# A change to a kernel

A Trainium2 kernel in Tile for eight cores. Each change is traced through the code before it is run; then its result is given, and at the end why.

## The inputs

From the reference program:

~~~python
D_MODEL = 1024
BATCH = 1
SEQ = 256
DEPTH = 1
CHUNK = 64
Q_BLOCK = 128
EPS = 1e-6
D_ATTN = D_MODEL // 2
HEAD_DIM = 64
N_HEADS = D_ATTN // HEAD_DIM
N_IDX_HEADS = 4
IDX_DIM = 64
TOPK_MAX = 256
D_POOL = D_MODEL // 2
POOL_WINDOWS = (2, 4, 8, 16)
N_POOL_GROUPS = len(POOL_WINDOWS)
POOL_GROUP_DIM = D_POOL // N_POOL_GROUPS
N_BRANCH = 2
N_EXPERTS = 32
TOP_K_EXPERTS = 4
D_EXPERT = D_MODEL
SWIGLU_LIMIT = 7.0
SWIGLU_ALPHA = 1.702
_WIDTHS = (D_ATTN, D_ATTN, D_ATTN, N_IDX_HEADS * IDX_DIM, IDX_DIM, N_IDX_HEADS, D_POOL, N_BRANCH * D_MODEL)
D_IN_PROJ = sum(_WIDTHS)
SPLIT_OFFSETS = tuple(int(v) for v in np.cumsum(_WIDTHS)[:-1])
kernel_name = "hybrid_dsa_pool_moe_block"
_drawn_inputs = setup_float32
def setup_float32(seed: int = 0) -> dict:
    key = jax.random.key(0)
    ks = jax.random.split(key, 20)
    f32 = jnp.float32
    nrm = lambda k, shape, s: jax.random.normal(k, shape, f32) * s
    return {
        "x": nrm(ks[0], (BATCH, SEQ, D_MODEL), 1.0),
        "attn_norm_g": 1.0 + nrm(ks[1], (DEPTH, D_MODEL), 0.05),
        "w_in": nrm(ks[2], (DEPTH, D_MODEL, D_IN_PROJ), D_MODEL ** -0.5),
        "q_norm_g": 1.0 + nrm(ks[3], (DEPTH, HEAD_DIM), 0.05),
        "k_norm_g": 1.0 + nrm(ks[4], (DEPTH, HEAD_DIM), 0.05),
        "pool_w": nrm(ks[5], (DEPTH, N_POOL_GROUPS, POOL_GROUP_DIM, POOL_GROUP_DIM), POOL_GROUP_DIM ** -0.5),
        "pool_b": nrm(ks[6], (DEPTH, D_POOL), 0.02),
        "pool_scale": 1.0 + nrm(ks[7], (DEPTH, D_POOL), 0.05),
        "w_branch_attn": nrm(ks[8], (DEPTH, D_ATTN, D_MODEL), D_ATTN ** -0.5),
        "w_branch_pool": nrm(ks[9], (DEPTH, D_POOL, D_MODEL), D_POOL ** -0.5),
        "w_out": nrm(ks[10], (DEPTH, D_MODEL, D_MODEL), D_MODEL ** -0.5),
        "ffn_norm_g": 1.0 + nrm(ks[11], (DEPTH, D_MODEL), 0.05),
        "router_w": nrm(ks[12], (DEPTH, D_MODEL, N_EXPERTS), D_MODEL ** -0.5),
        "router_b": nrm(ks[13], (DEPTH, N_EXPERTS), 0.01),
        "expert_w1": nrm(ks[14], (DEPTH, N_EXPERTS, D_MODEL, 2 * D_EXPERT), D_MODEL ** -0.5),
        "expert_b1": nrm(ks[15], (DEPTH, N_EXPERTS, 2 * D_EXPERT), 0.02),
        "expert_w2": nrm(ks[16], (DEPTH, N_EXPERTS, D_EXPERT, D_MODEL), D_EXPERT ** -0.5),
        "expert_b2": nrm(ks[17], (DEPTH, N_EXPERTS, D_MODEL), 0.02),
    }
def setup_float32(seed=0):
    import zlib
    import numpy as np
    out = dict(_drawn_inputs(seed))
    spreads = {}
    factors = {'q_norm_g': 4.13, 'k_norm_g': 3.072, 'expert_b1': 5.503, 'expert_b2': 6.362}
    for name, (base, spread) in spreads.items():
        noise = np.random.default_rng([zlib.crc32(name.encode()), seed]).standard_normal(out[name].shape)
        drawn = base * np.exp(spread * noise) if base else spread * noise
        out[name] = __import__('jax').numpy.asarray(drawn.astype(out[name].dtype))
    for name, factor in factors.items():
        out[name] = (out[name] * factor).astype(out[name].dtype)
    return out
def setup_inputs():
    return {k: jnp.asarray(v).astype(jnp.bfloat16) for k, v in setup_float32(0).items()}
~~~

## The kernel

This version passes the check below.

~~~python
import ml_dtypes
import numpy as np
import concourse.bass as bass
from concourse import mybir
from concourse.kernels.custom_comms.mesh import (
    tile_mesh_allgather_device,
    tile_mesh_alltoall_device,
)
F32 = mybir.dt.float32
BF = mybir.dt.bfloat16
F16 = mybir.dt.float16
ACT = mybir.ActivationFunctionType
ALU = mybir.AluOpType
AX = mybir.AxisListType
GROUPS = [list(range(8))]
EIGHT = ("core_a", "core_b", "hbm")
S = 256
D = 1024
CAP = 64
NEG = -1.0e30
ZAP = -3.0e38
RING = 26
AHEAD = 5
def input_shard_spec():
    return {
        "pool_w": (None, ("core_a", "core_b"), None, "hbm"),
        "pool_b": (None, EIGHT),
        "pool_scale": (None, EIGHT),
        "w_branch_attn": (None, None, EIGHT),
        "w_branch_pool": (None, None, EIGHT),
        "w_out": (None, None, ("core_a", "core_b")),
        "ffn_norm_g": (None, ("core_a", "core_b")),
        "router_w": (None, ("core_a", "core_b"), None),
        "expert_w1": (None, EIGHT, None, None),
        "expert_b1": (None, EIGHT, None),
        "expert_w2": (None, EIGHT, None, None),
        "expert_b2": (None, EIGHT, None),
    }
def _tables():
    t = np.arange(S)
    pool = np.zeros((4, S, S), np.float32)
    for g, w in enumerate((2, 4, 8, 16)):
        lo = np.maximum(t + 1 - w, 0)
        cnt = (t + 1 - lo).astype(np.float32)
        s = t[:, None]
        inside = (s >= lo[None]) & (s <= t[None])
        pool[g] = np.where(inside, 1.0 / cnt[None], 0.0) - np.eye(S, dtype=np.float32)
    adm = np.zeros((8, S), np.float32)
    for c in range(8):
        adm[c, (c // 2 + 1) * 64:] = NEG
    consts = np.zeros((128, 128 + 128 + 64), np.float32)
    consts[:, 0:128] = np.eye(128)
    consts[:, 128:256] = np.triu(np.ones((128, 128)), 1)
    consts[:, 256:320] = np.arange(64)[None]
    hot = np.zeros((5, 2, 4, CAP), np.float32)
    for e in range(4):
        hot[e, 0, e] = 1.0
        hot[e, 1, e] = 2.0
    hot[4, 0] = 1.0
    one = np.concatenate([np.zeros((1, D)), np.ones((1, D))], 1)
    b16 = ml_dtypes.bfloat16
    return pool.astype(np.float16), adm, consts.astype(b16), hot.reshape(5, -1).astype(b16), one.astype(b16)
def kernel(tc, ins, outs):
    nc = tc.nc
    pool_np, adm_np, consts_np, hot_np, one_np = _tables()
    pool_tab = nc.inline_tensor(pool_np, name="pool_tab")
    adm_tab = nc.inline_tensor(adm_np, name="adm_tab")
    const_tab = nc.inline_tensor(consts_np, name="const_tab")
    hot_tab = nc.inline_tensor(hot_np, name="hot_tab")
    one_tab = nc.inline_tensor(one_np, name="one_tab")
    sp_pid = nc.sync.partition_id()
    act_pid = nc.scalar.partition_id()
    dve_pid = nc.vector.partition_id()
    pe_pid = nc.tensor.partition_id()
    with (
        tc.tile_pool(name="ring", bufs=RING) as ring,
        tc.tile_pool(name="big", bufs=8) as bigp,
        tc.tile_pool(name="sb", bufs=1) as sb,
        tc.tile_pool(name="tmp", bufs=1) as tmp,
        tc.tile_pool(name="ps", bufs=7, space=bass.MemoryType.PSUM) as psp,
        tc.tile_pool(name="psw", bufs=1, space=bass.MemoryType.PSUM) as pswp,
        tc.manual_schedule(
            engines={mybir.EngineType.PE, mybir.EngineType.Activation, mybir.EngineType.DVE}
        ),
    ):
        def bank(name):
            return psp.tile([128, 512], F32, name=name, tag="bank")
        def big(shape, dt, name):
            return bigp.tile(shape, dt, name=name, tag="big")
        onesb = sb.tile([128, 384], BF, name="onesb")
        nc.vector.memset(onesb[:], 1.0)
        warm = sb.tile([1, 2], F32, name="warm")
        nc.vector.memset(warm[:], 0.0)
        nc.scalar.activation(warm[:, 1:2], warm[:, 0:1], ACT.Exp)
        pwarm = pswp.tile([128, 512], F32, name="pwarm")
        def keep_warm(n, cols=256):
            for _ in range(n):
                nc.tensor.matmul(
                    pwarm[:, 0:cols], onesb[:, 0:128], onesb[:, 0:cols], start=True, stop=True, skip_group_check=True
                )
        keep_warm(26, 128)
        xs = big([128, 2, D], BF, "xs")
        consts = sb.tile([128, 320], BF, name="consts")
        g1 = sb.tile([128, 8], BF, name="g1")
        nc.sync.dma_start(out=consts[:, 0:128], in_=const_tab[:, 0:128])
        nc.sync.dma_start(out=xs[:, 0, :], in_=ins["x"][0, 0:128, :])
        nc.sync.dma_start(out=xs[:, 1, :], in_=ins["x"][0, 128:256, :])
        nc.sync.dma_start(out=g1[:], in_=ins["attn_norm_g"][0].rearrange("(p k) -> p k", k=8))
        win = ins["w_in"][0].rearrange("(p k) c -> p k c", k=8)
        widx = sb.tile([128, 8, 324], BF, name="widx")
        nc.sync.dma_start(out=widx[:], in_=win[:, :, 1536:1860])
        adm = sb.tile([32, S], F32, name="adm")
        nc.sync.dma_start(out=adm[:], in_=adm_tab[bass.ds(sp_pid, 1), :].to_broadcast([32, S]))
        wqkvu = sb.tile([128, 8, 320], BF, name="wqkvu")
        nc.sync.dma_start(out=wqkvu[:, :, 0:64], in_=win[:, :, bass.ds(sp_pid * 64, 64)])
        nc.sync.dma_start(out=wqkvu[:, :, 64:128], in_=win[:, :, bass.ds(sp_pid * 64 + 512, 64)])
        nc.sync.dma_start(out=wqkvu[:, :, 128:192], in_=win[:, :, bass.ds(sp_pid * 64 + 1024, 64)])
        nc.sync.dma_start(out=wqkvu[:, :, 192:320], in_=win[:, :, bass.ds((sp_pid // 2) * 128 + 1860, 128)])
        ptab = sb.tile([128, 2, S], F16, name="ptab")
        nc.sync.dma_start(
            out=ptab[:],
            in_=pool_tab[bass.ds(sp_pid // 2, 1), :, :].rearrange("o (a p) t -> p (o a) t", p=128),
        )
        small = sb.tile([64, 4], BF, name="small")
        poolw = sb.tile([128, 64], BF, name="poolw")
        nc.sync.dma_start(out=poolw[:], in_=ins["pool_w"][0, 0])
        nc.sync.dma_start(out=consts[:, 128:320], in_=const_tab[:, 128:320])
        nc.gpsimd.dma_start(out=small[:, 0:1], in_=ins["q_norm_g"][0].unsqueeze(1))
        nc.gpsimd.dma_start(out=small[:, 1:2], in_=ins["k_norm_g"][0].unsqueeze(1))
        nc.gpsimd.dma_start(out=small[:, 2:3], in_=ins["pool_b"][0].unsqueeze(1))
        nc.gpsimd.dma_start(out=small[:, 3:4], in_=ins["pool_scale"][0].unsqueeze(1))
        wg = sb.tile([128, 8, 2, 128], BF, name="wg")
        nc.sync.dma_start(out=wg[:, :, 0, :], in_=win[:, :, bass.ds(sp_pid * 128 + 2372, 128)])
        nc.sync.dma_start(out=wg[:, :, 1, :], in_=win[:, :, bass.ds(sp_pid * 128 + 3396, 128)])
        wba = sb.tile([64, 8, 128], BF, name="wba")
        wbp = sb.tile([64, 8, 128], BF, name="wbp")
        nc.sync.dma_start(out=wba[:], in_=ins["w_branch_attn"][0].rearrange("(r p) c -> p r c", p=64))
        nc.sync.dma_start(out=wbp[:], in_=ins["w_branch_pool"][0].rearrange("(r p) c -> p r c", p=64))
        wo = sb.tile([128, 8, 256], BF, name="wo")
        nc.sync.dma_start(out=wo[:], in_=ins["w_out"][0].rearrange("(k p) c -> p k c", p=128))
        xown = sb.tile([128, 256], BF, name="xown")
        sp_half = sp_pid % 2
        nc.sync.dma_start(
            out=xown[:],
            in_=ins["x"][0, bass.ds(sp_half * 128, 128), bass.ds((sp_pid // 2) * 256, 256)],
        )
        rw = sb.tile([128, 2, 32], BF, name="rw")
        nc.gpsimd.dma_start(out=rw[:], in_=ins["router_w"][0].rearrange("(j p) e -> p j e", p=128))
        g2c = sb.tile([128, 2], BF, name="g2c")
        nc.gpsimd.dma_start(out=g2c[:], in_=ins["ffn_norm_g"][0].rearrange("(j p) -> p j", p=128))
        g2r = sb.tile([128, 256], BF, name="g2r")
        nc.gpsimd.dma_start(out=g2r[:], in_=ins["ffn_norm_g"][:, :].to_broadcast([128, 256]))
        rbr = sb.tile([128, 32], BF, name="rbr")
        nc.gpsimd.dma_start(out=rbr[:], in_=ins["router_b"][:, :].to_broadcast([128, 32]))
        b1 = sb.tile([5, 2 * D], BF, name="b1")
        b2 = sb.tile([4, D], BF, name="b2")
        hot = sb.tile([5, 2, 4, CAP], BF, name="hot")
        nc.gpsimd.dma_start(out=b1[0:4, :], in_=ins["expert_b1"][0])
        nc.gpsimd.dma_start(out=b1[4:5, :], in_=one_tab[:, :])
        nc.gpsimd.dma_start(out=b2[0:4, :], in_=ins["expert_b2"][0])
        nc.gpsimd.dma_start(out=hot[:].rearrange("p t e c -> p (t e c)"), in_=hot_tab[:, :])
        w1 = ins["expert_w1"]
        w2 = ins["expert_w2"]
        stages = [("w1", 0), ("w1", 1), ("w1", 2), ("w2", 0), ("w1", 3), ("w2", 1)]
        stream = [(kind, i, k) for kind, i in stages for k in range(8)]
        chunks = {}
        issued = []
        def load_chunk(key):
            kind, e, k = key
            if kind == "w1":
                t = ring.tile([128, 2, D], BF, name="chunk", tag="chunk")
                for j in range(2):
                    track(nc.sync.dma_start(
                        out=t[:, j, :], in_=w1[0, e, k * 128:(k + 1) * 128, j * D:(j + 1) * D]
                    ))
            else:
                t = ring.tile([128, 2, 4, 256], BF, name="chunk", tag="chunk")
                q, h = k // 2, k % 2
                for j in range(2):
                    track(nc.sync.dma_start(
                        out=t[:, j],
                        in_=w2[0, 2 * e + j, h * 512:(h + 1) * 512, q * 256:(q + 1) * 256].rearrange(
                            "(k p) c -> p k c", p=128
                        ),
                    ))
            chunks[key] = t
        def track(i):
            if len(issued) >= AHEAD:
                tc.add_manual_dep(
                    i.ins,
                    issued[-AHEAD].ins.name,
                    mybir.DependencyInfo(mybir.DependencyClass.Sync, mybir.DependencyReason.DATA),
                    reason="keep few weight loads in flight",
                )
            issued.append(i)
        for key in stream[:RING]:
            load_chunk(key)
        identb = consts[:, 0:128]
        tri = consts[:, 128:256]
        iota = consts[:, 256:320]
        identf = sb.tile([128, 128], F32, name="identf")
        ident16 = sb.tile([128, 128], F16, name="ident16")
        onesf = sb.tile([128, 128], F32, name="onesf")
        mhalf = sb.tile([128, 4], F32, name="mhalf")
        nc.gpsimd.memset(mhalf[:], -0.5)
        nc.gpsimd.memset(onesf[:], 1.0)
        g1f = sb.tile([128, 8], F32, name="g1f")
        nc.scalar.copy(g1f[:], g1[:])
        nc.vector.tensor_copy(identf[:], identb)
        hi = big([128, 8, S], BF, "hi")
        lo = big([128, 8, S], BF, "lo")
        ss = sb.tile([128, 2], F32, name="ss")
        junk = tmp.tile([128, D], BF, name="junk", tag="gm")
        pts = []
        for j in range(4):
            pts.append(psp.tile([128, 2, S], BF, name="xT", tag="bank"))
        for a in range(2):
            for k in range(8):
                nc.tensor.transpose(
                    pts[k // 2][:, k % 2, a * 128:(a + 1) * 128],
                    xs[:, a, :].rearrange("p (c k) -> p k c", k=8)[:, k, :],
                    identb,
                )
        for a in range(2):
            nc.vector.scalar_tensor_tensor(
                junk[:], xs[:, a, :], 1.0, xs[:, a, :], op0=ALU.mult, op1=ALU.mult, accum_out=ss[:, a:a + 1]
            )
        msq = sb.tile([128, 2], F32, name="msq")
        rs = sb.tile([128, 2], F32, name="rs")
        nc.vector.tensor_scalar(msq[:], ss[:], 1.0 / D, 1e-6, op0=ALU.mult, op1=ALU.add)
        nc.gpsimd.tensor_tensor(rs[:], msq[:], mhalf[:, 0:2], op=ALU.pow)
        for k in range(8):
            nc.scalar.activation(hi[:, k, :], pts[k // 2][:, k % 2, :], ACT.Copy, scale=g1f[:, k:k + 1])
        own = sb.tile([128, 2, 8, 32], BF, name="own")
        nc.scalar.copy(own[:, 0], hi[:, :, bass.ds(act_pid * 32, 32)])
        diag = tmp.tile([128, 2, 128], F32, name="diag", tag="dg")
        for k in range(8):
            nc.vector.scalar_tensor_tensor(
                lo[:, k, :], pts[k // 2][:, k % 2, :], g1f[:, k:k + 1], hi[:, k, :], op0=ALU.mult, op1=ALU.subtract
            )
        nc.vector.tensor_copy(own[:, 1], lo[:, :, bass.ds(dve_pid * 32, 32)])
        for a in range(2):
            nc.vector.tensor_scalar(diag[:, a, :], identf[:], rs[:, a:a + 1], None, op0=ALU.mult)
        pik = bank("pik")
        n = 0
        for k in range(8):
            for hl in (hi, lo):
                for c in range(2):
                    nc.tensor.matmul(
                        pik[c * 64:(c + 1) * 64, 0:S], widx[:, k, 256:320], hl[:, k, :], start=n == 0, stop=n == 15,
                        skip_group_check=True,
                    )
                n += 1
            keep_warm(1, 128)
        piq = bank("piq")
        for t in range(2):
            n = 0
            for j in range(2):
                for k in range(8):
                    nc.tensor.matmul(
                        piq[:, t * 32:(t + 1) * 32], widx[:, k, t * 128:(t + 1) * 128], own[:, j, k, :],
                        start=n == 0, stop=n == 15,
                    )
                    n += 1
        piw = bank("piw")
        n = 0
        for j in range(2):
            for k in range(8):
                nc.tensor.matmul(
                    piw[0:32, 0:4], own[:, j, k, :], widx[:, k, 320:324], start=n == 0, stop=n == 15
                )
                n += 1
        ik = sb.tile([128, S], F32, name="ik")
        nc.scalar.copy(ik[:], pik[:, 0:S])
        iq = sb.tile([128, 2, 32], F32, name="iq")
        nc.vector.tensor_copy(iq[:].rearrange("p a c -> p (a c)"), piq[:, 0:64])
        iw = sb.tile([32, 4], F32, name="iw")
        nc.vector.tensor_copy(iw[:], piw[0:32, 0:4])
        pb = bank("rsb")
        nc.tensor.matmul(pb[:, 0:S], onesf[:], diag[:].rearrange("p a c -> p (a c)"), start=True, stop=True)
        rsb = sb.tile([128, S], F32, name="rsb_s")
        relu = big([32, 4, S], F32, "relu")
        pd = [bank("pd0"), bank("pd1")]
        for t in range(2):
            for r in range(2):
                nc.tensor.matmul(
                    pd[r][0:32, t * S:(t + 1) * S], iq[r * 64:(r + 1) * 64, t, :], ik[r * 64:(r + 1) * 64, :],
                    start=True, stop=True,
                )
                nc.scalar.activation(relu[:, 2 * t + r, :], pd[r][0:32, t * S:(t + 1) * S], ACT.Relu)
        nc.scalar.copy(rsb[:], pb[:, 0:S])
        score = sb.tile([32, S], F32, name="score")
        nc.vector.tensor_scalar(score[:], relu[:, 0, :], iw[:, 0:1], None, op0=ALU.mult)
        for h in range(1, 4):
            nc.vector.scalar_tensor_tensor(
                score[:], relu[:, h, :], iw[:, h:h + 1], score[:], op0=ALU.mult, op1=ALU.add
            )
        nc.vector.tensor_tensor(score[:], score[:], rsb[0:32, :], op=ALU.mult)
        nc.vector.tensor_tensor(score[:], score[:], adm[:], op=ALU.add)
        top8 = sb.tile([32, 8, 8], F32, name="top8")
        for r in range(8):
            nc.vector.max(top8[:, r, :], score[:])
            nc.vector.match_replace(score[:], top8[:, r, :], score[:], ZAP)
        mask = sb.tile([32, S], BF, name="mask")
        nc.vector.tensor_scalar(mask[:], score[:], ZAP, NEG, op0=ALU.not_equal, op1=ALU.mult)
        maskg = big([32, 8, S], BF, "maskg")
        tile_mesh_allgather_device(
            tc, maskg[:], mask[:], "R p f -> S p R f", replica_groups=GROUPS, stream="mask"
        )
        nc.gpsimd.tensor_copy(ident16[:], identb)
        smallf = sb.tile([64, 4], F32, name="smallf")
        nc.gpsimd.tensor_copy(smallf[:], small[:])
        gqk = sb.tile([64, 1], F32, name="gqk")
        nc.gpsimd.tensor_tensor(gqk[:], smallf[:, 0:1], smallf[:, 1:2], op=ALU.mult)
        pbs = sb.tile([64, 1], F32, name="pbs")
        nc.gpsimd.tensor_tensor(pbs[:], smallf[:, 2:3], smallf[:, 3:4], op=ALU.mult)
        g2f = sb.tile([128, 2], F32, name="g2f")
        nc.gpsimd.tensor_copy(g2f[:], g2c[:])
        rwg = sb.tile([128, 2, 32], F32, name="rwg")
        for j in range(2):
            nc.gpsimd.tensor_scalar(rwg[:, j, :], rw[:, j, :], g2f[:, j:j + 1], 1.0, op0=ALU.mult, op1=ALU.mult)
        qk = sb.tile([128, 2, 2, 64], F32, name="qk")
        v = sb.tile([128, 2, 64], F16, name="v")
        u = sb.tile([128, 2, 128], F16, name="u")
        qs = sb.tile([128, 4], F32, name="qs")
        junk4 = tmp.tile([128, 64], F32, name="junk4")
        pps = [bank("pqkvu0"), bank("pqkvu1")]
        for a in range(2):
            pp = pps[a]
            n = 0
            for k in range(8):
                for hl in (hi, lo):
                    nc.tensor.matmul(
                        pp[:, 0:320], hl[:, k, a * 128:(a + 1) * 128], wqkvu[:, k, :], start=n == 0, stop=n == 15
                    )
                    n += 1
            nc.scalar.mul(u[:, a, :], pp[:, 192:320], rs[:, a:a + 1])
            nc.scalar.mul(qk[:, a].rearrange("p a c -> p (a c)"), pp[:, 0:128], rs[:, a:a + 1])
            for b in range(2):
                nc.scalar.activation(
                    junk4[:], qk[:, a, b, :], ACT.Square, accum_out=qs[:, 2 * a + b:2 * a + b + 1]
                )
            nc.scalar.mul(v[:, a, :], pp[:, 128:192], rs[:, a:a + 1])
        qm = sb.tile([128, 4], F32, name="qm")
        nc.gpsimd.tensor_scalar(qm[:], qs[:], 1.0 / 64, 1e-6, op0=ALU.mult, op1=ALU.add)
        qr = sb.tile([128, 4], F32, name="qr")
        nc.gpsimd.tensor_tensor(qr[:], qm[:], mhalf[:], op=ALU.pow)
        gt = sb.tile([128, 2, S], F32, name="gt")
        pgs = [bank("pg0"), bank("pg1")]
        def gate(b, ks):
            for k in ks:
                for j, hl in enumerate((hi, lo)):
                    nc.tensor.matmul(
                        pgs[b][:, 0:S], wg[:, k, b, :], hl[:, k, :], start=k == 0 and j == 0, stop=k == 7 and j == 1,
                        skip_group_check=True,
                    )
        gate(0, range(0, 4))
        ppl = bank("ppl")
        for a in range(2):
            nc.tensor.matmul(ppl[:, 0:S], u[:, a, :], ptab[:, a, :], start=a == 0, stop=a == 1)
        yp = sb.tile([128, S], F16, name="yp")
        nc.scalar.copy(yp[:], ppl[:, 0:S])
        gate(0, range(4, 8))
        ppw = bank("ppw")
        nc.tensor.matmul(ppw[0:64, 0:S], poolw[:], yp[:], start=True, stop=True)
        gate(1, range(0, 4))
        pqT = bank("pqT")
        for a in range(2):
            for b in range(2):
                nc.scalar.mul(qk[:, a, b, :], qk[:, a, b, :], qr[:, 2 * a + b:2 * a + b + 1])
                nc.tensor.transpose(
                    pqT[0:64, b * S + a * 128:b * S + (a + 1) * 128], qk[:, a, b, :], identf[:]
                )
        qkT = sb.tile([64, 2, S], F32, name="qkT")
        nc.scalar.mul(qkT[:, 0, :], pqT[0:64, 0:S], gqk[:])
        nc.scalar.copy(qkT[:, 1, :], pqT[0:64, S:2 * S])
        gate(1, range(4, 8))
        ypo = sb.tile([64, S], F16, name="ypo")
        nc.vector.tensor_scalar(ypo[:], ppw[0:64, 0:S], smallf[:, 3:4], pbs[:], op0=ALU.mult, op1=ALU.add)
        ypg = big([64, 8, S], F16, "ypg")
        tile_mesh_allgather_device(
            tc, ypg[:], ypo[:], "R p f -> S p R f", replica_groups=GROUPS, stream="pool"
        )
        for b in range(2):
            nc.vector.tensor_tensor(gt[:, b, :], pgs[b][:, 0:S], rsb[:], op=ALU.mult)
        pxo = psp.tile([128, 2, 128], BF, name="pxo", tag="bank")
        for j in range(2):
            nc.tensor.transpose(pxo[:, j, :], xown[:, j * 128:(j + 1) * 128], identb)
        xoT = sb.tile([128, 2, 128], F32, name="xoT")
        nc.scalar.copy(xoT[:], pxo[:])
        pls = [bank("pl0"), bank("pl1")]
        for a in range(2):
            nc.tensor.matmul(
                pls[a][:, 0:S], qkT[:, 0, a * 128:(a + 1) * 128], qkT[:, 1, :], start=True, stop=False,
                skip_group_check=True,
            )
        keep_warm(14)
        for a in range(2):
            for b in range(4):
                nc.tensor.matmul(
                    pls[a][b * 32:(b + 1) * 32, 0:S], identb[0:32, 0:32], maskg[:, a * 4 + b, :], start=False,
                    stop=b == 3, skip_group_check=True,
                )
        ppt = [
            psp.tile([128, 2, 128], F16, name="ppt0", tag="bank"),
            psp.tile([128, 2, 128], F16, name="ppt1", tag="bank"),
        ]
        mx = sb.tile([128, 2], F32, name="mx")
        nmx = sb.tile([128, 2], F32, name="nmx")
        pe = tmp.tile([128, 2, S], F32, name="pe", tag="th")
        sm = sb.tile([128, 2], F32, name="sm")
        rc = sb.tile([128, 2], F32, name="rc")
        pn = sb.tile([128, 2, S], F16, name="pn")
        pT = sb.tile([128, 2, S], F16, name="pT")
        for a in range(2):
            nc.vector.reduce_max(mx[:, a:a + 1], pls[a][:, 0:S], axis=AX.X)
            nc.vector.tensor_scalar(nmx[:, a:a + 1], mx[:, a:a + 1], -0.125, None, op0=ALU.mult)
            nc.scalar.activation(
                pe[:, a], pls[a][:, 0:S], ACT.Exp, bias=nmx[:, a:a + 1], scale=0.125, accum_out=sm[:, a:a + 1]
            )
        for a in range(2):
            nc.vector.reciprocal(rc[:, a:a + 1], sm[:, a:a + 1])
            nc.vector.tensor_scalar(pn[:, a], pe[:, a], rc[:, a:a + 1], None, op0=ALU.mult)
            for kb in range(2):
                nc.tensor.transpose(ppt[a][:, kb, :], pn[:, a, kb * 128:(kb + 1) * 128], ident16[:])
            dst = pT[:, :, a * 128:(a + 1) * 128]
            if a == 0:
                nc.scalar.copy(dst, ppt[a][:])
            else:
                nc.vector.tensor_copy(dst, ppt[a][:])
            if a == 0:
                keep_warm(2)
        nc.scalar.activation(gt[:].rearrange("p a c -> p (a c)"), gt[:].rearrange("p a c -> p (a c)"), ACT.Tanh, scale=0.5)
        py = bank("py")
        for kb in range(2):
            nc.tensor.matmul(py[0:64, 0:S], v[:, kb, :], pT[:, kb, :], start=kb == 0, stop=kb == 1)
        ya = sb.tile([64, S], F16, name="ya")
        nc.scalar.copy(ya[:], py[0:64, 0:S])
        yag = big([64, 8, S], F16, "yag")
        tile_mesh_allgather_device(
            tc, yag[:], ya[:], "R p f -> S p R f", replica_groups=GROUPS, stream="attn"
        )
        pbp = bank("pbp")
        for r in range(8):
            nc.tensor.matmul(pbp[:, 0:S], wbp[:, r, :], ypg[:, r, :], start=r == 0, stop=r == 7)
        keep_warm(16)
        m12 = tmp.tile([128, 2, S], F32, name="m12", tag="ln")
        m1, m2 = m12[:, 0], m12[:, 1]
        nc.vector.scalar_tensor_tensor(m2, gt[:, 1, :], 1.0, pbp[:, 0:S], op0=ALU.add, op1=ALU.mult)
        pba = bank("pba")
        for r in range(8):
            nc.tensor.matmul(pba[:, 0:S], wba[:, r, :], yag[:, r, :], start=r == 0, stop=r == 7)
        nc.vector.scalar_tensor_tensor(m1, gt[:, 0, :], 1.0, pba[:, 0:S], op0=ALU.add, op1=ALU.mult)
        mg = sb.tile([128, S], F16, name="mg")
        nc.vector.tensor_tensor(mg[:], m1, m2, op=ALU.add)
        mgg = big([128, 8, S], F16, "mgg")
        tile_mesh_allgather_device(
            tc, mgg[:], mg[:], "R p f -> S p R f", replica_groups=GROUPS, stream="merge"
        )
        keep_warm(36)
        pe_half = pe_pid % 2
        pxT = bank("pxT")
        for j in range(2):
            for r in range(8):
                nc.tensor.matmul(
                    pxT[:, j * 128:(j + 1) * 128], wo[:, r, j * 128:(j + 1) * 128],
                    mgg[:, r, bass.ds(pe_half * 128, 128)], start=r == 0, stop=r == 7,
                )
        x2T = sb.tile([128, 2, 128], F32, name="x2T")
        nc.vector.scalar_tensor_tensor(
            x2T[:].rearrange("p a c -> p (a c)"), pxT[:, 0:S], 0.5, xoT[:].rearrange("p a c -> p (a c)"),
            op0=ALU.mult, op1=ALU.add,
        )
        keep_warm(3)
        sqT = tmp.tile([128, 2, 128], F32, name="sqT", tag="dg")
        nc.scalar.activation(sqT[:].rearrange("p a c -> p (a c)"), x2T[:].rearrange("p a c -> p (a c)"), ACT.Square)
        prl = bank("prl")
        for j in range(2):
            nc.tensor.matmul(prl[:, 0:32], x2T[:, j, :], rwg[:, j, :], start=j == 0, stop=j == 1)
        for j in range(2):
            nc.tensor.matmul(prl[:, 32:33], sqT[:, j, :], onesf[:, 0:1], start=j == 0, stop=j == 1)
        part = sb.tile([128, 33], F32, name="part")
        nc.vector.tensor_copy(part[:], prl[:, 0:33])
        partg = sb.tile([128, 8, 33], F32, name="partg")
        tile_mesh_allgather_device(
            tc, partg[:], part[:], "R p f -> S p R f", replica_groups=GROUPS, stream="route"
        )
        px = bank("px")
        for r in range(8):
            nc.tensor.matmul(
                px[:, 0:S], mgg[:, r, bass.ds(pe_half * 128, 128)], wo[:, r, :], start=r == 0, stop=r == 7
            )
        x2 = sb.tile([128, 256], F32, name="x2")
        nc.vector.scalar_tensor_tensor(x2[:], px[:, 0:S], 0.5, xown[:], op0=ALU.mult, op1=ALU.add)
        x2s = sb.tile([128, 256], BF, name="x2s")
        nc.vector.tensor_tensor(x2s[:], x2[:], g2r[:], op=ALU.mult)
        x2g = big([128, 8, S], BF, "x2g")
        tile_mesh_allgather_device(
            tc, x2g[:], x2s[:], "R p f -> S p R f", replica_groups=GROUPS, stream="x2"
        )
        keep_warm(20)
        lv = sb.tile([128, 2, 33], F32, name="lv")
        nc.vector.tensor_reduce(lv[:], partg[:].rearrange("p (q a) f -> p a f q", a=2), axis=AX.X, op=ALU.add)
        ms2 = sb.tile([128, 2], F32, name="ms2")
        nc.vector.tensor_scalar(ms2[:], lv[:, :, 32], 1.0 / D, 1e-6, op0=ALU.mult, op1=ALU.add)
        rs2 = sb.tile([128, 2], F32, name="rs2")
        nc.gpsimd.tensor_tensor(rs2[:], ms2[:], mhalf[:, 0:2], op=ALU.pow)
        lg = sb.tile([128, 2, 32], F32, name="lg")
        v8 = sb.tile([128, 2, 8], F32, name="v8")
        nv = sb.tile([128, 2], F32, name="nv")
        ex = sb.tile([128, 2, 32], F32, name="ex")
        sel = sb.tile([128, 2, 32], F32, name="sel")
        den = sb.tile([128, 2], F32, name="den")
        for a in range(2):
            nc.vector.scalar_tensor_tensor(
                lg[:, a, :], lv[:, a, 0:32], rs2[:, a:a + 1], rbr[:], op0=ALU.mult, op1=ALU.add
            )
            nc.vector.max(v8[:, a, :], lg[:, a, :])
            nc.vector.tensor_scalar(sel[:, a, :], lg[:, a, :], v8[:, a, 3:4], None, op0=ALU.is_ge)
        selown = sb.tile([128, 2, 4], BF, name="selown")
        nc.vector.tensor_copy(selown[:], sel[:, :, bass.ds(dve_pid * 4, 4)])
        ppos = bank("ppos")
        nc.tensor.matmul(ppos[:, 0:4], tri, selown[:, 0, :], start=True, stop=True)
        nc.tensor.matmul(ppos[:, 4:8], onesb[:, 0:128], selown[:, 0, :], start=True, stop=False)
        nc.tensor.matmul(ppos[:, 4:8], tri, selown[:, 1, :], start=False, stop=True)
        pos = sb.tile([128, 8], F32, name="pos")
        nc.vector.scalar_tensor_tensor(
            pos[:], selown[:].rearrange("p a c -> p (a c)"), -1000.0, ppos[:, 0:8], op0=ALU.mult, op1=ALU.add
        )
        nc.vector.tensor_scalar(pos[:], pos[:], 1000.0, None, op0=ALU.add)
        nc.vector.tensor_scalar(nv[:], v8[:, :, 0], -1.0, None, op0=ALU.mult)
        keep_warm(6)
        P = sb.tile([128, 2, 4, CAP], F16, name="P")
        for a in range(2):
            for e in range(4):
                nc.vector.tensor_scalar(
                    P[:, a, e, :], iota, pos[:, a * 4 + e:a * 4 + e + 1], rs2[:, a:a + 1],
                    op0=ALU.is_equal, op1=ALU.mult,
                )
        for a in range(2):
            nc.scalar.activation(ex[:, a, :], lg[:, a, :], ACT.Exp, bias=nv[:, a:a + 1])
        hg = big([128, 8, 4, CAP], BF, "hg")
        pgt = []
        for k2 in range(4):
            pgt.append(bank("pgt"))
        for a in range(2):
            for k2 in range(4):
                for kk in range(2):
                    nc.tensor.matmul(
                        pgt[k2][:, kk * S:(kk + 1) * S], x2g[:, 2 * k2 + a, kk * 128:(kk + 1) * 128],
                        P[:, a].rearrange("p e c -> p (e c)"), start=a == 0 and kk == 0, stop=a == 1,
                        skip_group_check=True,
                    )
        for k2 in range(4):
            dst = hg[:, 2 * k2:2 * k2 + 2].rearrange("p k e c -> p (k e c)")
            if k2 % 2 == 0:
                nc.scalar.copy(dst, pgt[k2][:])
            else:
                nc.vector.tensor_copy(dst, pgt[k2][:])
        nc.vector.tensor_tensor(ex[:], ex[:], sel[:], op=ALU.mult)
        nc.vector.tensor_reduce(den[:], ex[:], axis=AX.X, op=ALU.add)
        nc.vector.reciprocal(den[:], den[:])
        comb = sb.tile([128, 2, 4], F32, name="comb")
        for a in range(2):
            nc.vector.tensor_scalar(
                comb[:, a, :], ex[:, a, bass.ds(dve_pid * 4, 4)], den[:, a:a + 1], 0.5, op0=ALU.mult, op1=ALU.mult
            )
        pcnt = bank("pcnt")
        for a in range(2):
            nc.tensor.matmul(pcnt[0:32, 0:4], onesb[:, 0:32], selown[:, a, :], start=a == 0, stop=a == 1)
        most = sb.tile([1, 1], F32, name="most")
        nc.vector.reduce_max(most[:], pcnt[0:1, 0:4], axis=AX.X)
        mosti = sb.tile([1, 1], mybir.dt.int32, name="mosti")
        nc.vector.tensor_copy(mosti[:], most[:])
        PwT = sb.tile([128, 2, 2, 128], F16, name="PwT")
        pw = sb.tile([128, 2, 2, 2, CAP], F16, name="pw")
        for pair in range(2):
            for a in range(2):
                for j in range(2):
                    e = 2 * pair + j
                    nc.gpsimd.tensor_scalar(
                        pw[:, pair, a, j, :], iota, pos[:, a * 4 + e:a * 4 + e + 1], comb[:, a, e:e + 1],
                        op0=ALU.is_equal, op1=ALU.mult,
                    )
        def scatter_matrix(pair):
            ppw2 = psp.tile([128, 2, 128], F16, name="ppw2", tag="bank")
            for a in range(2):
                nc.tensor.transpose(ppw2[:, a, :], pw[:, pair, a].rearrange("p e c -> p (e c)"), ident16[:])
            nc.scalar.copy(PwT[:, pair], ppw2[:])
        loaded = [RING]
        act = {}
        ob = big([128, 2, D], BF, "ob")
        ysb = big([128, 8, 256], BF, "ysb")
        hall = big([128, 8, S], BF, "hall")
        aall = big([128, 8, S], BF, "aall")
        wbuf = big([128, 8, 2, 128], BF, "wbuf")
        yov = big([128, 2, D], BF, "yov")
        nc.gpsimd.memset(yov[:], 0.0)
        def overflow():
            cov = sb.tile([128, 2, 4], F32, name="cov")
            nc.vector.scalar_tensor_tensor(
                cov[:].rearrange("p a e -> p (a e)"), pos[:], CAP - 0.5, comb[:].rearrange("p a e -> p (a e)"),
                op0=ALU.is_ge, op1=ALU.mult,
            )
            drs = sb.tile([128, 2, 128], F16, name="drs")
            for a in range(2):
                nc.vector.tensor_scalar(drs[:, a, :], identb, rs2[:, a:a + 1], None, op0=ALU.mult)
            for k in range(8):
                ph = bank("ph")
                for a in range(2):
                    nc.tensor.matmul(
                        ph[:, a * 128:(a + 1) * 128], x2g[:, 2 * (k // 2) + a, (k % 2) * 128:(k % 2 + 1) * 128],
                        drs[:, a, :], start=True, stop=True,
                    )
                nc.scalar.copy(hall[:, k, :], ph[:, 0:S])
            hgate = tmp.tile([128, 512], F32, name="hgate", tag="gm")
            htanh = tmp.tile([128, 512], F32, name="htanh", tag="th")
            hlin = tmp.tile([128, 512], F32, name="hlin", tag="ln")
            for e in range(4):
                for nn in range(8):
                    for h in range(2):
                        c = h * D + nn * 128
                        nc.gpsimd.dma_start(
                            out=wbuf[:, :, h, :], in_=w1[0, e, :, c:c + 128].rearrange("(k p) c -> p k c", p=128)
                        )
                    pg = bank("pgu")
                    for h in range(2):
                        c = h * D + nn * 128
                        for j in range(4):
                            nc.tensor.matmul(
                                pg[:, h * S + j * CAP:h * S + (j + 1) * CAP], b1[:, c:c + 128], hot[:, 0, e, :],
                                start=h == 0 and j == 0, stop=False, skip_group_check=True,
                            )
                        for k in range(8):
                            nc.tensor.matmul(
                                pg[:, h * S:(h + 1) * S], wbuf[:, k, h, :], hall[:, k, :],
                                start=False, stop=k == 7, skip_group_check=True,
                            )
                    nc.vector.tensor_scalar(hgate[:, 0:S], pg[:, 0:S], 7.0, None, op0=ALU.min)
                    nc.scalar.activation(htanh[:, 0:S], hgate[:, 0:S], ACT.Tanh, scale=0.851)
                    nc.vector.tensor_scalar(hlin[:, 0:S], pg[:, S:2 * S], -6.0, 8.0, op0=ALU.max, op1=ALU.min)
                    nc.vector.tensor_tensor(hlin[:, 0:S], hlin[:, 0:S], hgate[:, 0:S], op=ALU.mult)
                    nc.vector.scalar_tensor_tensor(
                        aall[:, nn, :], htanh[:, 0:S], 1.0, hlin[:, 0:S], op0=ALU.add, op1=ALU.mult
                    )
                for q in range(4):
                    nc.gpsimd.dma_start(
                        out=wbuf[:].rearrange("p k h c -> p k (h c)"),
                        in_=w2[0, e, :, q * 256:(q + 1) * 256].rearrange("(k p) c -> p k c", p=128),
                    )
                    for a in range(2):
                        pq = bank("pq")
                        for j in range(2):
                            nc.tensor.matmul(
                                pq[j * 64:(j + 1) * 64, 0:256], hot[0:4, 1, e, :], b2[:, q * 256:(q + 1) * 256],
                                start=True, stop=False, skip_group_check=True,
                            )
                        for k in range(8):
                            nc.tensor.matmul(
                                pq[:, 0:256], aall[:, k, a * 128:(a + 1) * 128],
                                wbuf[:, k].rearrange("p h c -> p (h c)"),
                                start=False, stop=k == 7, skip_group_check=True,
                            )
                        dst = yov[:, a, q * 256:(q + 1) * 256]
                        nc.vector.scalar_tensor_tensor(
                            dst, pq[:, 0:256], cov[:, a, e:e + 1], dst, op0=ALU.mult, op1=ALU.add
                        )
        def load_next():
            if loaded[0] < len(stream):
                load_chunk(stream[loaded[0]])
                loaded[0] += 1
        def expert_in(e):
            pgu = [bank("pgate"), bank("plin")]
            for h in range(2):
                for nn in range(8):
                    nc.tensor.matmul(
                        pgu[h][:, nn * CAP:(nn + 1) * CAP], b1[:, h * D + nn * 128:h * D + (nn + 1) * 128],
                        hot[:, 0, e, :], start=nn == 0, stop=False, skip_group_check=True,
                    )
            for k in range(8):
                wt = chunks[("w1", e, k)]
                for h in range(2):
                    for nn in range(8):
                        nc.tensor.matmul(
                            pgu[h][:, nn * CAP:(nn + 1) * CAP], wt[:, h, nn * 128:(nn + 1) * 128], hg[:, k, e, :],
                            start=False, stop=k == 7, skip_group_check=True,
                        )
                load_next()
                if e == 3:
                    keep_warm(2)
            gm = tmp.tile([128, 512], F32, name="gm", tag="gm")
            th = tmp.tile([128, 512], F32, name="th", tag="th")
            ln = tmp.tile([128, 512], F32, name="ln", tag="ln")
            at = tmp.tile([128, 512], BF, name="at", bufs=3)
            halves = [slice(0, 256), slice(256, 512)]
            for c in halves:
                nc.vector.tensor_scalar(gm[:, c], pgu[0][:, c], 7.0, None, op0=ALU.min)
                nc.scalar.activation(th[:, c], gm[:, c], ACT.Tanh, scale=0.851)
            for c in halves:
                nc.vector.tensor_scalar(ln[:, c], pgu[1][:, c], -6.0, 8.0, op0=ALU.max, op1=ALU.min)
                nc.vector.tensor_tensor(ln[:, c], ln[:, c], gm[:, c], op=ALU.mult)
                nc.vector.scalar_tensor_tensor(at[:, c], th[:, c], 1.0, ln[:, c], op0=ALU.add, op1=ALU.mult)
            act[e] = at
        def expert_out(pair, q):
            po = bank("po")
            for j in range(2):
                nc.tensor.matmul(
                    po[j * 64:(j + 1) * 64, 0:256], hot[0:4, 1, 2 * pair + j, :], b2[:, q * 256:(q + 1) * 256],
                    start=True, stop=False, skip_group_check=True,
                )
            for h in range(2):
                wt = chunks[("w2", pair, 2 * q + h)]
                for kk in range(4):
                    k = 4 * h + kk
                    for j in range(2):
                        nc.tensor.matmul(
                            po[j * 64:(j + 1) * 64, 0:256], act[2 * pair + j][:, k * CAP:(k + 1) * CAP], wt[:, j, kk, :],
                            start=False, stop=k == 7, skip_group_check=True,
                        )
                load_next()
            nc.scalar.copy(ob[:, pair, q * 256:(q + 1) * 256], po[:, 0:256])
        def scatter(pyy, pair, q):
            for a in range(2):
                nc.tensor.matmul(
                    pyy[a][:, 0:256], PwT[:, pair, a, :], ob[:, pair, q * 256:(q + 1) * 256],
                    start=False, stop=pair == 1, skip_group_check=True,
                )
        expert_in(0)
        load = nc.values_load(
            mosti[0:1, 0:1],
            engines=(
                mybir.EngineType.PE, mybir.EngineType.Activation, mybir.EngineType.DVE, mybir.EngineType.Pool,
            ),
            min_val=0, max_val=S,
        )
        with tc.If(load > CAP):
            overflow()
        expert_in(1)
        expert_in(2)
        scatter_matrix(0)
        for q in range(4):
            expert_out(0, q)
        expert_in(3)
        scatter_matrix(1)
        for q in range(4):
            pyy = [bank("pyy0"), bank("pyy1")]
            for a in range(2):
                nc.tensor.matmul(
                    pyy[a][:, 0:256], identb, yov[:, a, q * 256:(q + 1) * 256], start=True, stop=False,
                    skip_group_check=True,
                )
            scatter(pyy, 0, q)
            expert_out(1, q)
            scatter(pyy, 1, q)
            nc.scalar.copy(ysb[:, 2 * q, :], pyy[0][:, 0:256])
            nc.vector.tensor_copy(ysb[:, 2 * q + 1, :], pyy[1][:, 0:256])
        yr = big([128, 8, 256], BF, "yr")
        tile_mesh_alltoall_device(
            tc, yr[:], ysb[:], "R p S f -> S p R f", replica_groups=GROUPS, stream="y"
        )
        keep_warm(24)
        psum = bank("psum")
        for r in range(8):
            nc.tensor.matmul(psum[:, 0:S], identb, yr[:, r, :], start=r == 0, stop=r == 7)
        fin = sb.tile([128, S], BF, name="fin")
        nc.vector.tensor_tensor(fin[:], psum[:, 0:S], x2[:], op=ALU.add)
        fing = big([128, 8, 256], BF, "fing")
        tile_mesh_allgather_device(
            tc, fing[:], fin[:], "R p f -> S p R f", replica_groups=GROUPS, stream="fin"
        )
        fv = fing[:].rearrange("p (q a) f -> p a q f", a=2)
        for a in range(2):
            eng = nc.sync if a == 0 else nc.scalar
            eng.dma_start(
                out=outs[0][0, a * 128:(a + 1) * 128, :].rearrange("p (q f) -> p q f", q=4), in_=fv[:, a]
            )
~~~

## The check

Each version is built for the chip and then run in the instruction-level simulator with its race detector on. The run must end, and the outputs must be finite and agree with the reference within bounds. A version can fail by a data race, a semaphore race, a deadlock, NaN or inf, wrong values, a read of memory that it has not written, or a refusal by the build. The simulator fills memory that was never written with NaN and refuses most reads of bytes that still belong to an earlier tile. Tile gives a tile its slot at its first write; tiles of one tag take their slots in the order in which the code first writes them, while other ready work may be reordered; a deadlock over slots is found when the kernel is built.

## Change 1, to the kernel above

~~~diff
--- before.py
+++ after.py
@@ -161,7 +161,7 @@
         nc.gpsimd.dma_start(out=hot[:].rearrange("p t e c -> p (t e c)"), in_=hot_tab[:, :])
         w1 = ins["expert_w1"]
         w2 = ins["expert_w2"]
-        stages = [("w1", 0), ("w1", 1), ("w1", 2), ("w2", 0), ("w1", 3), ("w2", 1)]
+        stages = [("w1", 0), ("w1", 1), ("w1", 2), ("w1", 3), ("w2", 0), ("w2", 1)]
         stream = [(kind, i, k) for kind, i in stages for k in range(8)]
         chunks = {}
         issued = []
@@ -323,7 +323,7 @@
         v = sb.tile([128, 2, 64], F16, name="v")
         u = sb.tile([128, 2, 128], F16, name="u")
         qs = sb.tile([128, 4], F32, name="qs")
-        junk4 = tmp.tile([128, 64], F32, name="junk4")
+        junk4 = tmp.tile([128, 512], F32, name="junk4", tag="ln")
         pps = [bank("pqkvu0"), bank("pqkvu1")]
         for a in range(2):
             pp = pps[a]
@@ -338,7 +338,7 @@
             nc.scalar.mul(qk[:, a].rearrange("p a c -> p (a c)"), pp[:, 0:128], rs[:, a:a + 1])
             for b in range(2):
                 nc.scalar.activation(
-                    junk4[:], qk[:, a, b, :], ACT.Square, accum_out=qs[:, 2 * a + b:2 * a + b + 1]
+                    junk4[:, 0:64], qk[:, a, b, :], ACT.Square, accum_out=qs[:, 2 * a + b:2 * a + b + 1]
                 )
             nc.scalar.mul(v[:, a, :], pp[:, 128:192], rs[:, a:a + 1])
         qm = sb.tile([128, 4], F32, name="qm")
@@ -523,6 +523,9 @@
         nc.tensor.matmul(ppos[:, 0:4], tri, selown[:, 0, :], start=True, stop=True)
         nc.tensor.matmul(ppos[:, 4:8], onesb[:, 0:128], selown[:, 0, :], start=True, stop=False)
         nc.tensor.matmul(ppos[:, 4:8], tri, selown[:, 1, :], start=False, stop=True)
+        pcnt = bank("pcnt")
+        for a in range(2):
+            nc.tensor.matmul(pcnt[0:32, 0:4], onesb[:, 0:32], selown[:, a, :], start=a == 0, stop=a == 1)
         pos = sb.tile([128, 8], F32, name="pos")
         nc.vector.scalar_tensor_tensor(
             pos[:], selown[:].rearrange("p a c -> p (a c)"), -1000.0, ppos[:, 0:8], op0=ALU.mult, op1=ALU.add
@@ -551,37 +554,25 @@
                         P[:, a].rearrange("p e c -> p (e c)"), start=a == 0 and kk == 0, stop=a == 1,
                         skip_group_check=True,
                     )
+        nc.vector.tensor_tensor(ex[:], ex[:], sel[:], op=ALU.mult)
+        nc.vector.tensor_reduce(den[:], ex[:], axis=AX.X, op=ALU.add)
+        nc.vector.reciprocal(den[:], den[:])
+        comb = sb.tile([128, 2, 4], F32, name="comb")
+        for a in range(2):
+            nc.vector.tensor_scalar(
+                comb[:, a, :], ex[:, a, bass.ds(dve_pid * 4, 4)], den[:, a:a + 1], 0.5, op0=ALU.mult, op1=ALU.mult
+            )
+        most = sb.tile([1, 1], F32, name="most")
+        nc.vector.reduce_max(most[:], pcnt[0:1, 0:4], axis=AX.X)
+        mosti = sb.tile([1, 1], mybir.dt.int32, name="mosti")
+        nc.vector.tensor_copy(mosti[:], most[:])
         for k2 in range(4):
             dst = hg[:, 2 * k2:2 * k2 + 2].rearrange("p k e c -> p (k e c)")
             if k2 % 2 == 0:
                 nc.scalar.copy(dst, pgt[k2][:])
             else:
                 nc.vector.tensor_copy(dst, pgt[k2][:])
-        nc.vector.tensor_tensor(ex[:], ex[:], sel[:], op=ALU.mult)
-        nc.vector.tensor_reduce(den[:], ex[:], axis=AX.X, op=ALU.add)
-        nc.vector.reciprocal(den[:], den[:])
-        comb = sb.tile([128, 2, 4], F32, name="comb")
-        for a in range(2):
-            nc.vector.tensor_scalar(
-                comb[:, a, :], ex[:, a, bass.ds(dve_pid * 4, 4)], den[:, a:a + 1], 0.5, op0=ALU.mult, op1=ALU.mult
-            )
-        pcnt = bank("pcnt")
-        for a in range(2):
-            nc.tensor.matmul(pcnt[0:32, 0:4], onesb[:, 0:32], selown[:, a, :], start=a == 0, stop=a == 1)
-        most = sb.tile([1, 1], F32, name="most")
-        nc.vector.reduce_max(most[:], pcnt[0:1, 0:4], axis=AX.X)
-        mosti = sb.tile([1, 1], mybir.dt.int32, name="mosti")
-        nc.vector.tensor_copy(mosti[:], most[:])
         PwT = sb.tile([128, 2, 2, 128], F16, name="PwT")
-        pw = sb.tile([128, 2, 2, 2, CAP], F16, name="pw")
-        for pair in range(2):
-            for a in range(2):
-                for j in range(2):
-                    e = 2 * pair + j
-                    nc.gpsimd.tensor_scalar(
-                        pw[:, pair, a, j, :], iota, pos[:, a * 4 + e:a * 4 + e + 1], comb[:, a, e:e + 1],
-                        op0=ALU.is_equal, op1=ALU.mult,
-                    )
         def scatter_matrix(pair):
             ppw2 = psp.tile([128, 2, 128], F16, name="ppw2", tag="bank")
             for a in range(2):
@@ -686,12 +677,10 @@
                             start=False, stop=k == 7, skip_group_check=True,
                         )
                 load_next()
-                if e == 3:
-                    keep_warm(2)
             gm = tmp.tile([128, 512], F32, name="gm", tag="gm")
             th = tmp.tile([128, 512], F32, name="th", tag="th")
             ln = tmp.tile([128, 512], F32, name="ln", tag="ln")
-            at = tmp.tile([128, 512], BF, name="at", bufs=3)
+            at = tmp.tile([128, 512], BF, name="at", bufs=4)
             halves = [slice(0, 256), slice(256, 512)]
             for c in halves:
                 nc.vector.tensor_scalar(gm[:, c], pgu[0][:, c], 7.0, None, op0=ALU.min)
@@ -725,23 +714,30 @@
                     pyy[a][:, 0:256], PwT[:, pair, a, :], ob[:, pair, q * 256:(q + 1) * 256],
                     start=False, stop=pair == 1, skip_group_check=True,
                 )
-        expert_in(0)
-        load = nc.values_load(
+        most_tokens = nc.values_load(
             mosti[0:1, 0:1],
             engines=(
                 mybir.EngineType.PE, mybir.EngineType.Activation, mybir.EngineType.DVE, mybir.EngineType.Pool,
             ),
             min_val=0, max_val=S,
         )
-        with tc.If(load > CAP):
+        with tc.If(most_tokens > CAP):
             overflow()
-        expert_in(1)
-        expert_in(2)
-        scatter_matrix(0)
+        pw = sb.tile([128, 2, 2, 2, CAP], F16, name="pw")
+        for pair in range(2):
+            for a in range(2):
+                for j in range(2):
+                    e = 2 * pair + j
+                    nc.gpsimd.tensor_scalar(
+                        pw[:, pair, a, j, :], iota, pos[:, a * 4 + e:a * 4 + e + 1], comb[:, a, e:e + 1],
+                        op0=ALU.is_equal, op1=ALU.mult,
+                    )
+        for e in range(4):
+            expert_in(e)
+        for pair in range(2):
+            scatter_matrix(pair)
         for q in range(4):
             expert_out(0, q)
-        expert_in(3)
-        scatter_matrix(1)
         for q in range(4):
             pyy = [bank("pyy0"), bank("pyy1")]
             for a in range(2):
~~~

### Trace

1. Hunks in order.
 - `stages`: `w1` stage 3 moves ahead of `w2` stage 0; touches the `chunk` tag, 26 slots.
 - `junk4` becomes [128, 512] F32 in tag `ln`, with `junk4[:, 0:64]` written.
 - `pcnt` and its two matmuls move up behind `ppos`; tag `bank`, 7 slots.
 - The `ex`/`den`/`comb` block and `most`/`mosti` move ahead of the `hg` copies; `pw` leaves this place.
 - `keep_warm(2)` in expert 3 goes; `at` gets `bufs=4`.
 - `values_load` (now `most_tokens`) and the `If` move ahead of `expert_in(0)`; the `pw` writes follow them. All four `expert_in`, then both `scatter_matrix`, then `expert_out(0, q)`.

2. Stream order against use. `stream` has 48 keys. `stream[:26]` is w1 of experts 0, 1, 2 and chunks 0 and 1 of expert 3. `expert_in(0)` calls `load_next()` eight times, each after the matmuls of its chunk k, so entry 26+k takes the slot of entry k, whose readers are already written. First trip: entry 26 = (w1,3,2) after entry 0 is read. Middle trip: in `expert_in(1)` at k=0, entry 34 = (w2,0,2) takes entry 8's slot, just read. Last: `expert_in(2)` at k=5 loads entry 47 on entry 21 = (w1,2,5), just read. Every key used later exists: `("w1", 3, k)` is loaded by entry 31, `("w2", 0, ...)` by 39, `("w2", 1, ...)` by 47. The remaining calls fail `loaded[0] < len(stream)`.

3. Can the AHEAD dependencies close a cycle? Each load waits on the load five earlier. Entry 26 waits for expert 0's matmuls, which need entries below 26 only; entry 47 needs PE to pass entry 21. Dependencies always point to smaller entries and earlier PE work, so the order is acyclic. Loads on either side of the `If` are linked only from earlier to later.

4. How many `at` tiles are live? `expert_out(0, q)` reads `act[0]` and `act[1]` after `expert_in(3)` has written `act[3]`. With three slots PE would wait for a release behind itself; `bufs=4` gives four distinct slots. That suspicion ends with `at = tmp.tile([128, 512], BF, name="at", bufs=4)`.

5. Space. Growth is 1024 bytes for `at`, less 256 for the old `junk4`, so 768; `ln` was already 2048. The total is near the limit, so it is added up.
 - Ring: 26 × 4096 = 106496. `big`: 8 × 4096 = 32768. Together 139264.
 - `sb`: `onesb` to `poolw` 13920; `wg` 4096; `wba`+`wbp` 4096; `wo` 4096; `xown` to `rbr` 1220; `b1`, `b2`, `hot` 7168: subtotal 34596. Identities, `onesf`, `mhalf`, `g1f` and statistics 1352, `own` to `mask` 5136: 41084. The small products and `rwg` 288, `qk`, `v`, `u` 1792, `qs`/`qm`/`qr` 48, `gt` 2048, `yp`+`ypo` 1024, `qkT` 2048, `xoT` 1024, `mx` group 32: 49388. `pn`+`pT` 2048, `ya`+`mg` 1024, `x2T` 1024, `part`+`partg` 1188, `x2`+`x2s` 1536: 56208. Routing tiles 1176, `P` 1024, `comb`/`most`/`mosti` 40, `PwT`+`pw` 2048, `cov`+`drs` 544, `fin` 512: 61552.
 - `tmp` after: `gm`, `th`, `ln` 6144, `dg` 1024, `at` 4096 = 11264.
 Sum 139264 + 61552 + 11264 = 212080. Rounding small tiles up to 32 bytes adds about 656: 212736. The Trainium skill's SBUF page gives 224 KiB less 16 KiB of descriptor scratch, 212992 bytes. That leaves 256 bytes. It fits on printed lines; SBUF taken by the mesh helpers or by builder constants is not printed, so this remains a residual risk, not a finding.

6. Tag `ln` order. First writes run `junk4`, `m12`, `hlin` (in the `If`), then `ln` of experts 0 to 3. `junk4` is written only by ACT `Square` and never read; `m12`'s first write is DVE's `m2`, which waits for those ACT writes. They precede, in ACT order, the copies that lead to `pbp`, so nothing circular arises. `gm` runs `junk`, `hgate`, `gm`; `th` runs `pe`, `htanh`, `th`; the older holders are dead before the `If`. `pe`'s last reader is the `pn` write, long before.

7. PSUM slots around `pcnt`. First writes: `pxT`, `prl`, `px`, `ppos`, `pcnt`, `pgt` 0, 1, 2, 3. With seven slots, `pgt` 2 and 3 take those of `pxT` and `prl`, already read by `x2T` and `part`. Five banks (`pcnt`, four `pgt`) can be live together, under seven. `pcnt` is freed by `reduce_max(most...)`; before it on DVE come `pos`, `P`, and the `ex` product, which waits for ACT's `Exp`. ACT's `Exp` needs `lg` and `nv`, both earlier on DVE, and neither needs a later bank. No cycle. The write of `pcnt` and its read lie in `pcnt`'s own bank, with a semaphore through the tile; its `start=a == 0` clears bits of that bank only.

8. Moved reads on DVE. `ex` is read by `tensor_tensor(ex...)` now before the `hg` copies, yet the `Exp` activations are written before the `pgt` matmuls, ahead of this read. `den` is read by `reciprocal` after its reduce; `comb` reads both after. `mosti` is written by `tensor_copy(mosti[:], most[:])` before `values_load`. The old name `load` has one other use, the `If`, and that is renamed. The operands are unchanged, so legality does not move.

9. Does the earlier `If` see everything it reads? `overflow()` reads `pos`, `comb`, `rs2`, `x2g`, `b1`, `b2`, `hot`, `identb`. The last computed one is `comb`, written above. `yov` is zeroed by `nc.gpsimd.memset(yov[:], 0.0)` before the `If`. `ph` needs a bank: the `px` slot first, then `ppos`, `pcnt`, and the `pgt` banks, freed by the ACT and DVE copies written before the `If`. Those copies need only PE work before it. PE therefore enters the branch without waiting on anything behind it. The overflow result depends on no expert work.

10. Big-tag order. First writes after the eighth tile: `x2g`, `hg`, `yov`, branch tiles, `ob`, `ysb`, `yr`, `fing`. `hg` is now written before the `If` and read after it by all experts; the branch tiles take slots of earlier tiles, all dead. The expert move leaves this order as it was, and `fing` comes after `expert_in(3)`.

11. `pw` after the `If`. Who writes it before use? The eight Pool `tensor_scalar` writes precede `scatter_matrix(0)` in the code. They read `iota`, `pos`, `comb` in SBUF, with no PSUM operand, legal for Pool. ACT's `PwT` copy waits on PE, which waits on Pool; Pool waits on nothing from the experts. `PwT[:, 0]` and `[:, 1]` are both written before `scatter`.

12. Banks late on: `pgate` and `plin` of expert 3, two `ppw2`, then `po` four times. `po` is freed by the ACT copy to `ob`, in ACT order after the `PwT` copies. In the final loop `pyy0`, `pyy1` and `po` make three live per trip. The removed `keep_warm` wrote only `pwarm`, which nobody reads, so it carries no wait.

13. Weighing. No certain fault stands. The tightest place is SBUF, about 256 bytes below 212992, where a builder refusal is possible if unseen allocations exceed that. Second is the fourth live activation tile, settled by `bufs=4`. The riskiest new access is the branch's read of `comb` and the reuse of `pgt` banks ahead of the experts, closed by the `comb` writes and `hg` copies standing before `with tc.If(most_tokens > CAP)`. The forecast is that the version passes with unchanged values.

Verdict before the run: it passes the check (chance of passing: 85 in 100).

### Result

The version passed the check.

## Why change 1 passed

A near version was refused by the build:

~~~text
ValueError: Not enough space for pool "tmp" with 11.25 kb per partition, max_allocated=0 in MemoryType.SB. There was 11.09375 kb per partition left
Pool allocated at kernel.py:79
~~~

From that version to this one:

~~~diff
--- before.py
+++ after.py
@@ -324,5 +324,5 @@
         u = sb.tile([128, 2, 128], F16, name="u")
         qs = sb.tile([128, 4], F32, name="qs")
-        junk4 = tmp.tile([128, 64], F32, name="junk4")
+        junk4 = tmp.tile([128, 512], F32, name="junk4", tag="ln")
         pps = [bank("pqkvu0"), bank("pqkvu1")]
         for a in range(2):
@@ -339,5 +339,5 @@
             for b in range(2):
                 nc.scalar.activation(
-                    junk4[:], qk[:, a, b, :], ACT.Square, accum_out=qs[:, 2 * a + b:2 * a + b + 1]
+                    junk4[:, 0:64], qk[:, a, b, :], ACT.Square, accum_out=qs[:, 2 * a + b:2 * a + b + 1]
                 )
             nc.scalar.mul(v[:, a, :], pp[:, 128:192], rs[:, a:a + 1])
~~~

The tightest place is SBUF space. `bufs=4` on `at` adds 1024 bytes per partition to pool `tmp`. The near version kept `junk4` as its own [128, 64] F32 tile, so its `tmp` needed `gm`, `th`, `ln` 6144, `dg` 1024, `at` 4096 and `junk4` 256: 11520 bytes, the message's 11.25 kb. It had 11.09375 kb, 11360 bytes, and was refused for 160 bytes. Here `tag="ln"` puts `junk4` in a slot that already exists; `tmp` needs 11264 bytes and 96 remain.

Sharing the slot is safe. `junk4` is only ACT's discarded `Square` output, and the next `ln` tile, `m12`, is first written after it. `[:, 0:64]` keeps the output as wide as `qk[:, a, b, :]`.

The space rule comes from the message, the byte counts from the code.

The reordering holds as well. With all four `expert_in` before `expert_out(0, q)`, four activations are live, and `bufs=4` gives each its own slot. In the new `stages`, entry 26+i takes the slot of entry i, whose matmuls stand before that `load_next()`. `comb`, `mosti` and the `hg` copies stand before the moved `If`.

On a chip. No chip run of this version is shown, and a pass in the simulator leaves that open.

The trace in hindsight. The forecast was right. Step 5 decided it, by adding up the space, and step 6 closed the shared `ln` slot.

Step 5, "That leaves 256 bytes", is false, and step 13 repeats it: the message gives 11360 bytes for `tmp`, and 11264 are used, so 96 remain. Its printed subtotals recount correctly; 160 bytes lie outside its sum. The pass settles its doubt about unseen allocations.

Step 4, "PE would wait for a release behind itself", is false. `at` is written by DVE, so DVE would wait there for `act[0]`; PE reads `act[0]` in `expert_out(0, q)` before it first needs `act[3]`. How three slots would end is not run.

To carry over. When a change adds a buffer to a pool in a nearly full SBUF, recount that pool tag by tag, taking the name of an untagged tile as a tag of its own with its `bufs` slots; when a scratch tile moves into a shared tag, check that its last use precedes the next tile's first write.
